# A change to a kernel

A Trainium2 kernel in raw Bass. Each change is traced through the code before it is run; then its result is given, and at the end why.

## The inputs

From the reference program:

~~~python
D_MODEL = 2048
BATCH = 1
SEQ = 256
DEPTH = 2
HEAD_DIM = 64
A_Q_HEADS = D_MODEL // (2 * HEAD_DIM)
A_KV_HEADS = 2
A_WINDOW = 128
B_HEADS = D_MODEL // (2 * HEAD_DIM)
C_HEADS = D_MODEL // HEAD_DIM
C_PAIRS = ((128, 1), (512, 4), (2048, 16))
BLOCK = 128
D_FF = ((8 * D_MODEL // 3 + 255) // 256) * 256
N_EVEN = (DEPTH + 1) // 2
N_ODD = DEPTH // 2
EVEN_IN = (A_Q_HEADS + 2 * A_KV_HEADS + 3 * B_HEADS) * HEAD_DIM
EVEN_OUT = (A_Q_HEADS + B_HEADS) * HEAD_DIM
ODD_IN = 3 * C_HEADS * HEAD_DIM
ODD_OUT = C_HEADS * HEAD_DIM
RMS_EPS = 1e-6
kernel_name = 'hybrid_swa_sink_stickbreak_dilated'
_drawn_inputs = setup_inputs
def setup_inputs(seed: int = 0) -> dict:
    key = jax.random.key(seed)
    ks = jax.random.split(key, 15)
    def normal(k, shape, scale):
        return jax.random.normal(k, shape, jnp.float32) * scale
    out_scale = (2.0 * DEPTH) ** -0.5
    return {
        'x': normal(ks[0], (BATCH, SEQ, D_MODEL), 1.0),
        'attn_norm': 1.0 + normal(ks[1], (DEPTH, D_MODEL), 0.1),
        'ffn_norm': 1.0 + normal(ks[2], (DEPTH, D_MODEL), 0.1),
        'even_w_in': normal(ks[3], (N_EVEN, D_MODEL, EVEN_IN), D_MODEL ** -0.5),
        'even_q_norm': 1.0 + normal(ks[4], (N_EVEN, HEAD_DIM), 0.1),
        'even_k_norm': 1.0 + normal(ks[5], (N_EVEN, HEAD_DIM), 0.1),
        'even_sinks': normal(ks[6], (N_EVEN, A_Q_HEADS), 0.5),
        'even_w_out': normal(ks[7], (N_EVEN, EVEN_OUT, D_MODEL), EVEN_OUT ** -0.5 * out_scale),
        'odd_w_in': normal(ks[8], (N_ODD, D_MODEL, ODD_IN), D_MODEL ** -0.5),
        'odd_q_norm': 1.0 + normal(ks[9], (N_ODD, HEAD_DIM), 0.1),
        'odd_k_norm': 1.0 + normal(ks[10], (N_ODD, HEAD_DIM), 0.1),
        'odd_w_out': normal(ks[11], (N_ODD, ODD_OUT, D_MODEL), ODD_OUT ** -0.5 * out_scale),
        'ffn_w_gate': normal(ks[12], (DEPTH, D_MODEL, D_FF), D_MODEL ** -0.5),
        'ffn_w_up': normal(ks[13], (DEPTH, D_MODEL, D_FF), D_MODEL ** -0.5),
        'ffn_w_down': normal(ks[14], (DEPTH, D_FF, D_MODEL), D_FF ** -0.5 * out_scale),
    }
def setup_inputs(seed=0):
    import zlib
    import numpy as np
    out = dict(_drawn_inputs(seed))
    spreads = {}
    factors = {'even_q_norm': 6.21,
     'even_k_norm': 5.646,
     'even_sinks': 23.683,
     'odd_q_norm': 4.162,
     'odd_k_norm': 4.096}
    for name, (base, spread) in spreads.items():
        noise = np.random.default_rng([zlib.crc32(name.encode()), seed]).standard_normal(out[name].shape)
        drawn = base * np.exp(spread * noise) if base else spread * noise
        out[name] = __import__('jax').numpy.asarray(drawn.astype(out[name].dtype))
    for name, factor in factors.items():
        out[name] = (out[name] * factor).astype(out[name].dtype)
    return out
~~~

## The kernel

This version passes the check below. Parts that the changes do not touch are left out, as marked.

~~~python
from contextlib import ExitStack, contextmanager
import numpy as np
import concourse.bass as bass
from concourse import mybir
F32 = mybir.dt.float32
F32R = mybir.dt.float32r
ALU = mybir.AluOpType
ACT = mybir.ActivationFunctionType
AX_X = mybir.AxisListType.X
P = 128
HD = 64
GROUP = 8
NB = 512
CHUNK = 4 * NB
HALF = CHUNK // 2
RAW = 4
SPLIT = 4
AHEAD = 3
EPS = 1e-6
NEG = -1e30
PLAIN_Q, PLAIN_K = -1, -2
S384 = 3 * P
PAIRS = GROUP // 2
FOUR = (0, 1, 2, 3)
GROUPS_A = ((4, 7, 10, 13, 16, 19, 22, 25, 28, 31, 34), (0, 1, 2, 3, None, 4, 5, 6, 7))
FIRST_B = ((38, 41, 44, 47, 50, 53), FOUR)
SLOTS24 = ((1, 5, 9, 13, 17, 21), FOUR)
class Count:
    def __init__(self):
        self.c, self.per, self.i = 0, 0, None
    def past(self, n):
        return self.i is not None or self.c >= n
    def value(self, more=0, unit=1):
        at = (self.c + more) * unit
        return at if self.i is None else self.i * (self.per * unit) + at
    def slot(self, ring, more=0):
        assert self.per % ring == 0
        return (self.c + more) % ring
    def turn(self, ring, more=0, plus=0, unit=1):
        at = ((self.c + more) // ring + plus) * unit
        return at if self.i is None else self.i * (self.per // ring * unit) + at
class Counts:
    def __init__(self):
        self.half = Count()
        self.chunk = Count()
        self.x = Count()
        self.xT = Count()
        self.rms = Count()
        self.norm = Count()
        self.qkT = Count()
        self.pair = Count()
        self.hT = Count()
        self.kt = Count()
        self.sets = [Count(), Count()]
    @contextmanager
    def loop(self, eng, rounds, sets=(0, 0), **per):
        known = {"half": self.half, "chunk": self.chunk, "norm": self.norm, "qkT": self.qkT, "pair": self.pair,
                 "hT": self.hT, "kt": self.kt}
        every = [(v, per.get(k, 0)) for k, v in known.items()] + list(zip(self.sets, sets))
        start = [v.c for v, _ in every]
        with eng.Fori(0, rounds) as i:
            for v, k in every:
                v.i, v.per = (i, k) if k else (None, 0)
            yield i
            for (v, k), c in zip(every, start):
                assert v.c == c + k, (v.c, c, k)
                v.i, v.c, v.per = None, c + rounds * k, 0
def steps_at(slots, k, kind):
    at, pairs = slots
    out = []
    for i, t in enumerate(at):
        qk, mid, pv = (pairs[v] if 0 <= v < len(pairs) else None for v in (i, i - 1, i - 2))
        gone = sum(v is not None for v in pairs[:max(i - 2, 0)])
        if t == k:
            last = [("qk", qk, gone), ("hi", pv, gone)]
            out += [("mid", mid, gone), ("pv", pv, gone)] + (last if kind == "stick" else last[::-1])
        if t + 1 == k:
            out += [("scale", qk, gone), ("lo", pv, gone)]
    return [step for step in out if step[1] is not None]
def make_constants(n_a, n_c):
# ... lines 81 to 88 left out
    parts = {
# ... lines 90 to 96 left out
        "slopes": np.tile(np.concatenate([2.0 ** (-8.0 * np.arange(1, n_a + 1) / n_a),
# ... lines 98 to 102 left out
def decoder_kernel(nc, widths, x_in, attn_norm, ffn_norm, even_w_in, even_q_norm, even_k_norm, even_sinks,
                   even_w_out, odd_w_in, odd_q_norm, odd_k_norm, odd_w_out, w_gate, w_up, w_down,
                   consts, c_mask_in, out):
    _, SEQ, D = x_in.shape
    FF = w_gate.shape[2]
    MT = SEQ // P
    KT = D // P
    JB = D // NB
    FB = FF // NB
    FK = FF // P
    NA = even_sinks.shape[1]
    NC = D // HD
    CG = NC // GROUP
    assert MT == 2 and KT == 16 and JB == 4 and NA == 2 * GROUP and FF % NB == 0
    AQ, AK = NA * HD, 2 * HD
# ... lines 118 to 121 left out
    BIG = ("minus_dist", "a_mask", "b_keep", "b_mask", "tri", "ones")
    CONSTS = len(widths) - 1 - len(BIG) + 8 + 1
    HALVES = 4 + 8 * 8 + 2 * 4 * 8 + 3 * CG * 8 + 2 * (2 * FB * 8 + FK * 2)
    BQ = AQ + 2 * AK
    with ExitStack() as ctx:
        def sb(name, shape, dt, stack=ctx):
            return stack.enter_context(nc.sbuf_tensor(name, shape, dt))
        def sem(name):
            return ctx.enter_context(nc.semaphore(name))
# ... lines 131 to 137 left out
        with ExitStack() as s1:
            stage_hi = sb("stage_hi", [P, 4, SEQ], F32R, s1)
            stage_lo = sb("stage_lo", [P, 4, SEQ], F32R, s1)
            hT = sb("hT", [P, FK, SEQ], F32, s1)
            silu_g = sb("silu_g", [P, MT, NB], F32, s1)
            hid = sb("hid", [P, MT, NB], F32, s1)
        oT_hi = sb("oT_hi", [P, KT, SEQ], F32R)
        oT_lo = sb("oT_lo", [P, KT, SEQ], F32R)
        q_nat = sb("q_nat", [P, MT, NB], F32)
        k_nat = sb("k_nat", [P, MT, NB], F32)
        v_nat = sb("v_nat", [P, MT, NB], F32)
        qT = sb("qT", [P, 4, SEQ], F32)
        kT = sb("kT", [P, 4, SEQ], F32)
        sq = sb("sq", [P, MT, NB], F32)
        s_buf = sb("s_buf", [P, 2, S384], F32)
        p_buf = sb("p_buf", [P, 2, S384], F32)
        t_buf = sb("t_buf", [P, 2, S384], F32)
        c = {n: sb(n, [P, w], F32) for n, w in widths.items()}
        ident = c["ident"]
        gains = sb("gains", [P, 2 * 2 * KT], F32)
        qk_gain = sb("qk_gain", [P, 4], F32)
        sinks = sb("sinks", [P, NA], F32)
        sumsq = sb("sumsq", [P, MT, JB], F32)
        msq = sb("msq", [P, MT], F32)
# ... lines 162 to 169 left out
        acc = [ctx.enter_context(nc.psum_tensor(f"acc{i}", [P, NB], F32)) for i in range(4)]
        work_all = ctx.enter_context(nc.psum_tensor("work", [P, 4, NB], F32))
        work = [work_all[:, i, :] for i in range(4)]
# ... lines 173 to 182 left out
        acc_free = [sem(f"acc_free{i}") for i in range(2)]
# ... lines 184 to 201 left out
        pt_ready = sem("pt_ready")
        log_ready = sem("log_ready")
        mid_ready = sem("mid_ready")
        o_done = sem("o_done")
        ohi_ready = sem("ohi_ready")
        oT_ready = sem("oT_ready")
        hT_done = sem("hT_done")
        hT_ready = sem("hT_ready")
        shi_ready = sem("shi_ready")
        slo_ready = sem("slo_ready")
        abs_ready = sem("abs_ready")
        exp_ready = sem("exp_ready")
        sum_made = sem("sum_made")
# ... lines 215 to 225 left out
        def xT_banks(j, pair):
            return (work[0:2], work[2:4], acc[0:2])[j % 2 if pair is None else pair]
        def heads_view(t):
            return t.rearrange("p m (h d) -> p (m h) d", d=HD)
        k_dup = k_nat[:, 0, :].rearrange("p (m n) -> p m n", m=MT)
        def score_banks(j, kind):
            b0 = 0 if kind == "soft" else 2 * (j % 2)
            return work_all[:, b0:b0 + 2, 0:S384]
        def out_banks(j, kind):
            b0 = 2 if kind == "soft" else 2 * (j % 2)
            return work_all[:, b0:b0 + 2, S384:NB]
        def both(t):
            return t.unsqueeze(1).broadcast_to([P, 2, S384])
        def taken_out(eng, n):
            for free, taken in zip(acc_free, n.sets):
                if taken.past(1):
                    eng.wait_ge(free, taken.value())
        def walk(eng, e):
# ... lines 244 to 246 left out
            def half(**what):
                e.half(**what)
                n.half.c += 1
            def evacuate(dst, acc_set):
                e.evacuate(dst, acc_set)
                n.sets[acc_set].c += 1
            def xT(gain, j, needs=None, pair=None):
                e.xT(gain, j, needs, pair)
                n.xT.c += 1
            def norm_b(t):
                e.norm_b(t)
                n.norm.c += 1
            def qkT(src, dst, gain):
                e.qkT(src, dst, gain)
                n.qkT.c += 1
            def attend(slots, k, kind, kt0, layer_c=None, kv=None):
                for what, j, gone in steps_at(slots, k, kind):
                    e.attend(what, j, gone, kind, kt0, layer_c, kv)
                if k == slots[0][-1] + 1:
                    n.pair.c += sum(v is not None for v in slots[1])
            def block(acc_set, src=(xT_hi, xT_lo), extra=None, first=False, added=None):
                x0 = n.xT.c // JB * JB if n.xT.c % JB else n.xT.c - JB
                for k in range(8):
                    half(src=src, kts=(2 * k, 2 * k + 1), acc_set=acc_set, start=k == 0, stop=k == 7,
                         needs=(xT_ready, x0 + k // 2 + 1) if first else None, added=added)
                    if extra:
                        extra(k)
            def residual(banks):
                e.residual(banks)
                n.x.c += 1
            def down_residual(j, behind=0):
                e.down_residual(j, behind)
                n.x.c += 1
            def rms(step):
                if 0 <= step < JB:
                    e.squares(step)
                if step == JB:
                    e.rms()
                    n.rms.c += 1
# ... lines 286 to 309 left out
            def feed_forward(layer):
                x0 = n.x.c
                def with_gate(k):
                    if k == 1:
                        xT(2 + layer, 3, x0)
                    rms(k - 2)
                block(0, extra=with_gate, first=True, added=x0 - 1)
                e.gate(0)
                n.sets[0].c += 1
                block(1, added=x0)
                e.up(1)
                n.sets[1].c += 1
                def hidden(j):
                    e.hidden(j)
                    n.hT.c += 1
                def ff_block(j, extra=None):
                    block(0, extra=lambda k: hidden(j) if k == 2 else None)
                    e.gate(0)
                    n.sets[0].c += 1
                    block(1, extra=extra)
                    e.up(1)
                    n.sets[1].c += 1
                def stage(kt, slot):
                    e.stage(kt, slot)
                    n.kt.c += 1
                with n.loop(eng, FB - 2, half=16, sets=(1, 1), hT=1) as j:
                    ff_block(j)
                ff_block(FB - 2, lambda k: stage(0, 0) if k == 5 else None)
                def rows(at, tiles=4, start=False):
                    for t in range(tiles):
                        half(down=0, stage=t, start=start and t == 0)
                        if start and t == 0:
                            hidden(FB - 1)
                        stage(at + t + 1, (t + 1) % 4)
                        half(down=1, stage=t, start=start and t == 0)
                rows(0, start=True)
                with n.loop(eng, FK // 4 - 2, half=8, kt=4) as j:
                    rows(j * 4 + 4)
                rows(FK - 4, tiles=2)
                x0 = n.x.c
                stage(FK - 1, 3)
                half(down=0, stage=2, staged_since=1)
# ... lines 352 to 375 left out
            def with_a_queries(k):
                rms(k + 1)
                if k == 3:
                    e.evacuate_kv(1)
                    n.sets[1].c += 1
                if k == 4:
                    norm_a(k_dup)
                if k == 6:
                    norm_b(k_dup)
# ... lines 385 to 424 left out
            def with_queries(k):
                if k == 0:
                    down_residual(3, 1)
                if k == 1:
                    xT(1, 2, x0, pair=1)
                if k == 3:
                    xT(1, 3, x0 + 1, pair=0)
                rms(k - 2)
# ... lines 433 to 442 left out
                def at(t):
                    attend(SLOTS24, t, "soft", g * 4, slope0)
                    if t in (11, 19):
                        norm_a(q_nat if t == 11 else k_nat)
                    if t in (14, 22):
                        norm_b(q_nat if t == 14 else k_nat)
                    if t == 21:
                        qkT(q_nat, qT, 2)
# ... lines 451 to 460 left out
            feed_forward(1)
        def nothing(*args, **named):
            return None
        class Steps:
            def __init__(self, begin=nothing, first_split=nothing, half=nothing, evacuate=nothing,
                         evacuate_kv=nothing, xT=nothing, norm_a=nothing, norm_b=nothing, qkT=nothing,
                         attend=nothing, partial=nothing, residual=nothing, down_residual=nothing,
                         squares=nothing, rms=nothing, gate=nothing, up=nothing, hidden=nothing, stage=nothing):
                self.n, self.begin, self.first_split = None, begin, first_split
                self.half, self.evacuate, self.evacuate_kv, self.xT = half, evacuate, evacuate_kv, xT
                self.norm_a, self.norm_b, self.qkT, self.attend = norm_a, norm_b, qkT, attend
                self.partial, self.residual, self.down_residual = partial, residual, down_residual
                self.squares, self.rms = squares, rms
                self.gate, self.up, self.hidden, self.stage = gate, up, hidden, stage
        block = ctx.enter_context(nc.Block())
        @block.sync
        def _(sp):
            n = Counts()
            def chunk(src, tiles=None):
                if n.chunk.past(RAW):
                    sp.wait_ge(lo_ready, n.chunk.value(1 - RAW, unit=2))
                s = n.chunk.slot(RAW)
                dst = raw[:, s, :]
                if tiles:
                    dst = dst.rearrange("p (t n) -> p t n", t=tiles)
                sp.dma_start(dst, src).then_inc(raw_loaded[s], 16)
                n.chunk.c += 1
            def columns(w, cols, which=range(KT // 4)):
                wv = w.rearrange("(c t p) n -> c p t n", t=4, p=P)
                for k in which:
                    chunk(wv[k][:, :, cols], 4)
            def out_projection(w):
                for which in (range(3), [3]):
                    for j in range(JB):
                        columns(w, slice(j * NB, (j + 1) * NB), which)
            def feed_forward(layer):
                with n.loop(sp, FB, chunk=8) as j:
                    columns(w_gate[layer], bass.ds(j * NB, NB))
                    columns(w_up[layer], bass.ds(j * NB, NB))
                with n.loop(sp, FK // 4 - 1, chunk=4) as j:
                    for t in range(4):
                        chunk(w_down[layer][bass.ds(j * (4 * P) + t * P, P), :])
                for t in (FK - 4, FK - 3):
                    chunk(w_down[layer][t * P:(t + 1) * P, :])
                rest = w_down[layer][(FK - 2) * P:, :].rearrange("(t p) n -> p t n", p=P)
                for b in range(2):
                    chunk(rest[:, :, b * HALF:(b + 1) * HALF], 2)
# ... lines 508 to 538 left out
        def _(pool):
            def begin():
                for name in widths:
                    if name not in BIG and name != "ident":
                        pool.dma_start(c[name][:, :],
                                       consts[:, OFF[name]:OFF[name] + widths[name]]).then_inc(const_loaded, 16)
                for col, g in enumerate((even_q_norm, even_k_norm, odd_q_norm, odd_k_norm)):
                    for r in range(2):
                        pool.dma_start(qk_gain[r * HD:(r + 1) * HD, col:col + 1],
                                       g.rearrange("a d -> d a")).then_inc(const_loaded, 16)
                pool.dma_start(sinks[:, :], even_sinks[0:1, :].broadcast_to([P, NA])).then_inc(const_loaded, 16)
                pool.wait_ge(const_loaded, 16 * CONSTS)
            def rms():
                pool.wait_ge(msq_ready, e.n.rms.value(1))
                pool.tensor_tensor(rstd[:, :], msq[:, :], c["half"][:, 0:MT], ALU.pow).then_inc(rstd_ready, 1)
            def norm_b(t):
                pool.wait_ge(hsum_ready, e.n.norm.value(1))
                w = GROUP if t is k_dup else MT * GROUP
                pool.tensor_tensor(hrstd[:, 0:w], hsum[:, 0:w], c["half"][:, 0:w], ALU.pow).then_inc(hrstd_ready, 1)
            e = Steps(begin=begin, rms=rms, norm_b=norm_b)
            walk(pool, e)
        @block.scalar
        def _(act):
            def split(more):
                n = e.n
                if n.half.i is None and n.half.c + more >= HALVES:
                    return
                s, r = n.half.slot(SPLIT, more), n.half.slot(2 * RAW, more)
                act.wait_ge(raw_loaded[r // 2], n.half.turn(2 * RAW, more, plus=1, unit=16))
                if n.half.i is not None or n.half.c + more >= SPLIT:
                    act.wait_ge(half_used, n.half.value(more + 1 - SPLIT))
                act.activation(w_hi[:, s, :], raw[:, r // 2, (r % 2) * HALF:(r % 2 + 1) * HALF],
                               ACT.Copy).then_inc(hi_ready, 1)
            def begin():
                for r, g in ((0, attn_norm), (2 * KT, ffn_norm)):
                    act.dma_start(s_buf[r:r + 2 * KT, 0, 0:P],
                                  g.rearrange("l (t p) -> (l t) p", p=P)).then_inc(gain_loaded, 16)
                act.preload_act_table_set("natural_log_exp_and_others")
                act.wait_ge(gainT_done, 1)
                act.activation(gains[:, :], work[3][:, 0:4 * KT], ACT.Copy).then_inc(gains_ready, 1)
                act.wait_ge(gains_ready, 1)
            def evacuate(dst, acc_set):
                n = e.n
                act.wait_ge(half_used, n.half.value())
                act.wait_ge(rstd_ready, n.rms.value())
                if dst is v_nat:
                    act.wait_ge(o_done, n.pair.value())
                elif n.qkT.past(1):
                    act.wait_ge(qkT_done, n.qkT.value())
                for m in range(MT):
                    last = act.activation(dst[:, m, :], acc[2 * acc_set + m][:, :], ACT.Copy, scale=rstd[:, m:m + 1])
                last.then_inc(acc_free[acc_set], 1)
            def evacuate_kv(acc_set):
                act.wait_ge(half_used, e.n.half.value())
                act.wait_ge(rstd_ready, 1)
                for m in range(MT):
                    for g in range(2):
                        for r in range(2):
                            act.activation(k_dup[:, m, (2 * g + r) * HD:(2 * g + r + 1) * HD],
                                           acc[2 * acc_set + m][:, g * HD:(g + 1) * HD], ACT.Copy,
                                           scale=rstd[:, m:m + 1])
                    last = act.activation(v_nat[:, m, 0:AK], acc[2 * acc_set + m][:, AK:2 * AK], ACT.Copy,
                                          scale=rstd[:, m:m + 1])
                last.then_inc(acc_free[acc_set], 1)
            def xT_high(gain, j, needs, pair):
                act.wait_ge(xT_done, e.n.xT.value(1))
                for t in range(4):
                    kt = 4 * j + t
                    last = act.activation(xT_hi[:, kt, :],
                                          xT_banks(j, pair)[t // 2][:, (t % 2) * SEQ:(t % 2 + 1) * SEQ],
                                          ACT.Copy, scale=gains[:, gain * KT + kt:gain * KT + kt + 1])
                last.then_inc(xhi_ready, 1)
            def squares(j):
                n = e.n
                if n.rms.c == 0:
# ... lines 614 to 616 left out
                if n.rms.c or j:
                    act.wait_ge(sumsq_ready, n.rms.c * JB + j)
                for m in range(MT):
                    waste = (t_buf, p_buf)[m][:, :, :].rearrange("p a b -> p (a b)")[:, 0:NB]
                    last = act.activation(waste, x[:, m, j * NB:(j + 1) * NB], ACT.Square,
                                          accum_out=sumsq[:, m, j:j + 1])
                last.then_inc(sumsq_ready, 1)
            def qkT(src, dst, gain):
                act.wait_ge(qkT_done, e.n.qkT.value(1))
                if e.n.qkT.c == 0 and e.n.qkT.i is None:
                    act.wait_ge(qgain_made, 1)
                banks = work[2:4] if dst is kT else work[0:2]
                if src is k_dup:
                    banks = banks[0:1]
                scale = {PLAIN_Q: HD ** -0.5, PLAIN_K: 1.0}[gain] if gain < 0 else qk_gain[:, gain:gain + 1]
                for b, bank in enumerate(banks):
                    last = act.activation(dst[:, 2 * b:2 * b + 2, :].rearrange("p a b -> p (a b)"), bank[:, :],
                                          ACT.Copy, scale=scale)
                last.then_inc(qkT_ready, 1)
            def attend(what, j, gone, kind, kt0, slope, kv):
                n = e.n
                pair = n.pair.value(j + 1)
                before = n.pair.value(j) if n.pair.past(1) or j else None
                if what == "hi":
                    act.wait_ge(o_done, pair)
                    dst = oT_hi[:, bass.ds(kt0 + j, 1), :].rearrange("p a (m q) -> p (a m) q", m=MT)
                    act.activation(dst, out_banks(j, kind), ACT.Copy).then_inc(ohi_ready, 1)
                if (what, kind) == ("mid", "soft"):
                    act.wait_ge(mid_done, pair)
                    if before is not None:
                        act.wait_ge(o_done, before)
                    act.activation(t_buf[:, :, :], work_all[:, 2:4, 0:S384], ACT.Copy).then_inc(pt_ready, 1)
                if (what, kind) == ("mid", "stick"):
                    act.wait_ge(s_ready, pair)
                    act.activation(p_buf[:, :, :], p_buf[:, :, :], ACT.Exp).then_inc(pt_ready, 1)
                if (what, kind) == ("qk", "soft"):
                    act.wait_ge(s_ready, pair)
                    if before is not None:
                        act.wait_ge(mid_done, before)
                    for b in range(2):
                        for m, (lo, hi) in enumerate(((0, P), (P, S384))):
                            last = act.activation(p_buf[:, b, lo:hi], s_buf[:, b, lo:hi], ACT.Exp,
                                                  bias=nmax[:, b, m:m + 1], accum_out=den[:, b, m:m + 1])
                        if kv is not None:
                            at = slope + 2 * j + b
                            last = act.activation(sink_e[:, b, :], nmax[:, b, :], ACT.Exp, bias=sinks[:, at:at + 1])
                    last.then_inc(p_made, 1)
                if (what, kind) == ("qk", "stick"):
                    act.wait_ge(s_done, pair)
                    act.wait_ge(mid_ready, before)
                    k = pair - NA // 2
                    act.activation(s_buf[:, :, :], score_banks(j, kind), ACT.Abs).then_inc(abs_ready, 1)
                    act.wait_ge(abs_ready, k)
                    act.activation(s_buf[:, :, :], s_buf[:, :, :], ACT.Exp, scale=-1.0).then_inc(exp_ready, 1)
                    act.wait_ge(exp_ready, k)
                    act.activation(s_buf[:, :, :], s_buf[:, :, :], ACT.Ln, bias=1.0).then_inc(log_ready, 1)
            def gate(acc_set):
                n = e.n
                act.wait_ge(half_used, n.half.value())
                act.wait_ge(rstd_ready, n.rms.value())
                if n.sets[1].past(1):
                    act.wait_ge(acc_free[1], n.sets[1].value())
                for m in range(MT):
                    last = act.activation(silu_g[:, m, :], acc[2 * acc_set + m][:, :], ACT.Silu,
                                          scale=rstd[:, m:m + 1])
                last.then_inc(acc_free[acc_set], 1)
            def hidden(j):
                act.wait_ge(hT_done, e.n.hT.value(1))
                for b in range(2):
                    last = act.activation(hT[:, bass.ds(j * 4 + 2 * b, 2), :].rearrange("p a b -> p (a b)"),
                                          work[2 + b][:, :], ACT.Copy)
                last.then_inc(hT_ready, 1)
            def stage(kt, t):
                n = e.n
                act.wait_ge(hT_ready, n.hT.value())
                if n.kt.past(4):
                    act.wait_ge(half_used, n.half.value(-4))
                act.activation(stage_hi[:, t, :], hT[:, bass.ds(kt, 1), :].rearrange("p a b -> p (a b)"),
                               ACT.Copy).then_inc(shi_ready, 1)
            e = Steps(begin=begin, first_split=split, half=lambda **w: split(AHEAD), evacuate=evacuate,
                      evacuate_kv=evacuate_kv, xT=xT_high, squares=squares, qkT=qkT, attend=attend,
                      gate=gate, hidden=hidden, stage=stage)
            walk(act, e)
        @block.vector
        def _(dve):
            def split(more):
                n = e.n
                if n.half.i is None and n.half.c + more >= HALVES:
                    return
                s, r = n.half.slot(SPLIT, more), n.half.slot(2 * RAW, more)
                dve.wait_ge(hi_ready, n.half.value(more + 1))
                dve.tensor_tensor(w_lo[:, s, :], raw[:, r // 2, (r % 2) * HALF:(r % 2 + 1) * HALF],
                                  w_hi[:, s, :].bitcast(F32), ALU.subtract).then_inc(lo_ready, 1)
            def first_split(k):
                if k < AHEAD - 1:
                    split(k)
            def evacuate_kv(acc_set):
                dve.wait_ge(const_loaded, 16 * CONSTS)
                for col in (0, 2):
                    last = dve.tensor_scalar(qk_gain[:, col:col + 1], qk_gain[:, col:col + 1], HD ** -0.5, None,
                                             ALU.mult)
                last.then_inc(qgain_made, 1)
            def xT_low(gain, j, needs, pair):
                dve.wait_ge(xhi_ready, e.n.xT.value(1))
                for t in range(4):
                    kt = 4 * j + t
                    last = dve.scalar_tensor_tensor(
                        out=xT_lo[:, kt, :], in0=xT_banks(j, pair)[t // 2][:, (t % 2) * SEQ:(t % 2 + 1) * SEQ],
                        scalar=gains[:, gain * KT + kt:gain * KT + kt + 1], in1=xT_hi[:, kt, :].bitcast(F32),
                        op0=ALU.mult, op1=ALU.subtract)
                last.then_inc(xT_ready, 1)
            def rms():
                k = e.n.rms.value(1)
                dve.wait_ge(sumsq_ready, k * JB)
                dve.tensor_reduce(msq[:, :], sumsq[:, :, :], AX_X, ALU.add).then_inc(sum_made, 1)
                dve.wait_ge(sum_made, k)
                dve.tensor_scalar(msq[:, :], msq[:, :], 1.0 / D, EPS, ALU.mult, ALU.add).then_inc(msq_ready, 1)
            def norm_a(t):
                k = e.n.norm.value(1)
                v = heads_view(t)
                w = v.shape[1]
                sqv = sq[:, :, :].rearrange("p m n -> p (m n)")[:, 0:w * HD].rearrange("p (h d) -> p h d", d=HD)
                taken_out(dve, e.n)
                dve.tensor_tensor(sqv, v, v, ALU.mult).then_inc(sq_made, 1)
                dve.wait_ge(sq_made, k)
                dve.tensor_reduce(hsum[:, 0:w], sqv, AX_X, ALU.add).then_inc(hsum_made, 1)
                dve.wait_ge(hsum_made, k)
                dve.tensor_scalar(hsum[:, 0:w], hsum[:, 0:w], 1.0 / HD, EPS, ALU.mult, ALU.add).then_inc(hsum_ready, 1)
            def norm_b(t):
                v = heads_view(t)
                w = v.shape[1]
                dve.wait_ge(hrstd_ready, e.n.norm.value(1))
                dve.tensor_tensor(v, v, hrstd[:, 0:w].unsqueeze(2).broadcast_to([P, w, HD]),
                                  ALU.mult).then_inc(normed, 1)
            def attend(what, j, gone, kind, kt0, slope, kv):
                n = e.n
                pair = n.pair.value(j + 1)
# ... lines 754 to 772 left out
                        last = dve.scalar_tensor_tensor(out=s_buf[:, b, :], in0=c["minus_dist"][:, :],
                                                        scalar=c["slopes"][:, at], in1=work[b][:, 0:S384],
                                                        op0=ALU.mult, op1=ALU.add)
# ... lines 776 to 817 left out
            def partial(banks, j):
                n = e.n
                dve.wait_ge(half_used, n.half.value())
                dve.wait_ge(sumsq_ready, n.rms.value(unit=JB))
                for m in range(MT):
                    xs = x[:, m, j * NB:(j + 1) * NB]
                    last = dve.tensor_tensor(xs, banks[m][:, :], xs, ALU.add)
                last.then_inc(acc_free[j % 2], 1)
            def residual(banks):
                n = e.n
                j = n.x.c % JB
                dve.wait_ge(half_used, n.half.value())
                for s in range(2):
                    dve.wait_ge(acc_free[s], n.sets[s].value())
                for m in range(MT):
                    xs = x[:, m, j * NB:(j + 1) * NB]
                    last = dve.tensor_tensor(xs, banks[m][:, :], xs, ALU.add)
                last.then_inc(x_ready, 1)
            def down_residual(j, behind):
                n = e.n
                final = n.x.c >= 3 * JB
                halves = n.x.c // (2 * JB) * 2 + j // 2
                dve.wait_ge(sumsq_ready, n.rms.value(unit=JB))
                for m in range(MT):
                    at = MT * (j % 2) + m
# ... lines 843 to 851 left out
                    last.then_inc(x_ready, 1)
            def up(acc_set):
                n = e.n
                dve.wait_ge(half_used, n.half.value())
                dve.wait_ge(acc_free[0], n.sets[0].value())
                if n.hT.past(1):
                    dve.wait_ge(hT_done, n.hT.value())
                for m in range(MT):
                    last = dve.scalar_tensor_tensor(out=hid[:, m, :], in0=acc[2 * acc_set + m][:, :],
                                                    scalar=rstd[:, m:m + 1], in1=silu_g[:, m, :],
                                                    op0=ALU.mult, op1=ALU.mult)
                last.then_inc(acc_free[acc_set], 1)
            def stage(kt, t):
                dve.wait_ge(shi_ready, e.n.kt.value(1))
                dve.tensor_tensor(stage_lo[:, t, :], hT[:, bass.ds(kt, 1), :].rearrange("p a b -> p (a b)"),
                                  stage_hi[:, t, :].bitcast(F32), ALU.subtract).then_inc(slo_ready, 1)
            e = Steps(first_split=first_split, half=lambda **w: split(AHEAD - 1), evacuate_kv=evacuate_kv, xT=xT_low,
                      rms=rms, norm_a=norm_a, norm_b=norm_b, attend=attend, partial=partial,
                      residual=residual, down_residual=down_residual, up=up, stage=stage)
            walk(dve, e)
        @block.tensor
        def _(pe):
            def begin():
                pe.wait_ge(gain_loaded, 16 * 3)
                pe.transpose(work[3][:, 0:4 * KT], s_buf[0:4 * KT, 0, 0:P],
                             ident[0:4 * KT, 0:4 * KT]).then_inc(gainT_done, 1)
            def three(out_ps, x_hi, x_lo, wh, wl, start, stop):
                pe.matmul(out_ps, x_hi, wh, start=start, stop=False)
                pe.matmul(out_ps, x_hi, wl, start=False, stop=False)
                return pe.matmul(out_ps, x_lo, wh, start=False, stop=stop)
            def half(src=None, kts=None, acc_set=None, start=False, stop=False, width=NB, needs=None,
                     added=None, down=None, stage=None, staged_since=0):
                n = e.n
                s = n.half.slot(SPLIT)
                pe.wait_ge(lo_ready, n.half.value(1))
                if down is None:
                    if start and n.sets[acc_set].past(1):
                        pe.wait_ge(acc_free[acc_set], n.sets[acc_set].value())
                    if start and added is not None:
                        pe.wait_ge(x_ready, added)
                    if needs is not None:
                        pe.wait_ge(*needs)
                    for a, kt in enumerate(kts):
                        wh, wl = (w[:, s, a * width:(a + 1) * width] for w in (w_hi, w_lo))
                        for m in range(MT):
                            rows = slice(m * P, (m + 1) * P)
                            last = three(acc[2 * acc_set + m][:, 0:width], src[0][:, kt, rows], src[1][:, kt, rows],
                                         wh, wl, start and a == 0, stop and a == len(kts) - 1)
                else:
                    if down == 0:
                        pe.wait_ge(slo_ready, n.kt.value(-staged_since))
                    if start:
                        pe.wait_ge(acc_free[down], n.sets[down].value())
                    for b in (1, 0) if start else (0, 1):
                        if start and (down, b) == (1, 0):
                            pe.wait_ge(hT_ready, n.hT.value())
                        wh, wl = (w[:, s, b * NB:(b + 1) * NB] for w in (w_hi, w_lo))
                        for m in range(MT):
                            rows = slice(m * P, (m + 1) * P)
                            last = three(down_bank[2 * down + b][m][:, :], stage_hi[:, stage, rows],
                                         stage_lo[:, stage, rows], wh, wl, start, stop)
                            if stop and (b, m) != (1, MT - 1):
                                last.then_inc(sums_done, 1)
                last.then_inc(half_used, 1)
            def four_by_two(src, banks, tiles=4):
                for t in range(tiles):
                    for m in range(MT):
                        at = (t % 2) * SEQ + m * P
                        last = pe.transpose(banks[t // 2][:, at:at + P], src(m, t), ident[:, :])
                return last
            def xT(gain, j, needs, pair):
                n = e.n
                if needs is None:
                    pe.wait_ge(x_loaded[j], 32)
                else:
                    pe.wait_ge(x_ready, needs)
                if n.xT.c >= 2:
                    pe.wait_ge(xT_ready, n.xT.c - 1)
                if n.xT.c == 1:
                    pe.wait_ge(gains_ready, 1)
                four_by_two(lambda m, t: x[:, m, (4 * j + t) * P:(4 * j + t + 1) * P],
                            xT_banks(j, pair)).then_inc(xT_done, 1)
            def qkT(src, dst, gain):
                n = e.n
                if gain < 0:
                    taken_out(pe, n)
                else:
                    pe.wait_ge(normed, n.norm.value())
                if dst is kT and n.pair.past(1):
                    pe.wait_ge(oT_ready, n.pair.value())
                banks = work[2:4] if dst is kT else work[0:2]
                four_by_two(lambda m, t: src[:, m, t * P:(t + 1) * P], banks,
                            2 if src is k_dup else 4).then_inc(qkT_done, 1)
            def hidden(j):
                n = e.n
                pe.wait_ge(acc_free[1], n.sets[1].value())
                if n.hT.past(1):
                    pe.wait_ge(hT_ready, n.hT.value())
                four_by_two(lambda m, t: hid[:, m, t * P:(t + 1) * P], work[2:4]).then_inc(hT_done, 1)
            def attend(what, j, gone, kind, kt0, slope, kv):
                n = e.n
                pair = n.pair.value(j + 1)
                rows = [slice(b * HD, (b + 1) * HD) for b in range(2)]
                if what == "pv":
                    pe.wait_ge(pt_ready, pair)
                    if n.pair.past(1) or j:
                        pe.wait_ge(oT_ready, n.pair.value(j))
                    pt, o = t_buf if kind == "soft" else p_buf, out_banks(j, kind)
                    for k, m, first, stop in ((0, 1, True, False), (0, 0, True, True), (1, 1, False, True)):
                        for b in range(2):
                            h = 2 * (j % 4) + b if kv is None else j // 4
                            last = pe.matmul(o[rows[b], m, :], v_nat[:, k, h * HD:(h + 1) * HD],
                                             pt[:, b, (k + m) * P:(k + m + 1) * P], start=first, stop=stop)
                    last.then_inc(o_done, 1)
                if (what, kind) == ("mid", "soft"):
                    pe.wait_ge(mid_ready, pair)
                    if n.pair.past(1) or j:
                        pe.wait_ge(pt_ready, n.pair.value(j))
                    if n.pair.past(1) or gone:
                        pe.wait_ge(oT_ready, n.pair.value(gone))
                    for b in range(2):
                        for k in range(3):
                            last = pe.transpose(work[2 + b][:, k * P:(k + 1) * P], p_buf[:, b, k * P:(k + 1) * P],
                                                ident[:, :])
                    last.then_inc(mid_done, 1)
                if (what, kind) == ("mid", "stick"):
                    pe.wait_ge(mid_ready, pair)
                    pe.wait_ge(oT_ready, n.pair.value(gone))
                    banks = score_banks(j, kind)
                    for b in range(2):
                        pe.matmul(banks[:, b, :], c["tri"][:, :], t_buf[:, b, :], start=False, stop=False,
                                  skip_group_check=True)
                        last = pe.matmul(banks[:, b, P:SEQ], c["ones"][:, :], t_buf[:, b, SEQ:S384], start=False,
                                         stop=True, skip_group_check=True)
                    last.then_inc(mid_done, 1)
                if what == "qk" and j % PAIRS == 0:
                    pe.wait_ge(qkT_ready, n.qkT.value())
                    taken_out(pe, n)
                if (what, kind) == ("qk", "soft"):
                    key = j if kv is None else j // 4
                    for m, (lo, hi) in ((1, (P, S384)), (0, (0, P))):
                        for b in range(2):
                            last = pe.matmul(work[b][:, lo:hi], qT[rows[b], j % 4, m * P:(m + 1) * P],
                                             kT[rows[b], key, 0:hi - lo], start=True, stop=True)
                    last.then_inc(s_done, 1)
                if (what, kind) == ("qk", "stick"):
                    banks = score_banks(j, kind)
                    for b in range(2):
                        pe.matmul(banks[:, b, 0:SEQ], kT[rows[b], j, 0:P], qT[rows[b], j, :], start=True, stop=False,
                                  skip_group_check=True)
                    for b in range(2):
                        last = pe.matmul(banks[:, b, SEQ:S384], kT[rows[b], j, P:SEQ], qT[rows[b], j, P:SEQ],
                                         start=False, stop=False, skip_group_check=True)
                    last.then_inc(s_done, 1)
            e = Steps(begin=begin, half=half, xT=xT, qkT=qkT, hidden=hidden, attend=attend)
            walk(pe, e)
_INS = ['x', 'attn_norm', 'ffn_norm', 'even_w_in', 'even_q_norm', 'even_k_norm', 'even_sinks', 'even_w_out',
        'odd_w_in', 'odd_q_norm', 'odd_k_norm', 'odd_w_out', 'ffn_w_gate', 'ffn_w_up', 'ffn_w_down']
def kernel(**inputs):
    import numpy as _np
    import concourse.bacc as _bacc
# ... lines 1013 to 1017 left out
    for name, a in [(name, inputs[name]) for name in _INS] + [('consts', consts), ('c_mask', c_mask)]:
        a = _np.ascontiguousarray(a)
        arrays[f"in_{name}_dram"] = a
        args.append(nc.dram_tensor(f"in_{name}_dram", a.shape, _mybir.dt.from_np(a.dtype), kind="ExternalInput").ap())
    args.append(nc.dram_tensor("out_0_dram", inputs['x'].shape, _mybir.dt.float32, kind="ExternalOutput").ap())
# ... lines 1023 to 1026 left out
~~~

## The check

Each version is built for the chip and then run in the instruction-level simulator with its race detector on. The run must end, and the outputs must be finite and agree with the reference within bounds. A version can fail by a data race, a semaphore race, a deadlock, NaN or inf, wrong values, a read of memory that it has not written, or a refusal by the build. The simulator fills memory that was never written with NaN and refuses most reads of bytes that still belong to an earlier tile.

## Change 1, to the kernel above

~~~diff
--- before.py
+++ after.py
@@ -4,6 +4,7 @@
 from concourse import mybir
 F32 = mybir.dt.float32
 F32R = mybir.dt.float32r
+U16 = mybir.dt.uint16
 ALU = mybir.AluOpType
 ACT = mybir.ActivationFunctionType
 AX_X = mybir.AxisListType.X
@@ -141,6 +142,8 @@
             hT = sb("hT", [P, FK, SEQ], F32, s1)
             silu_g = sb("silu_g", [P, MT, NB], F32, s1)
             hid = sb("hid", [P, MT, NB], F32, s1)
+            words = sb("words", [P, 2, MT, NB], U16, s1)
+            wordsT = sb("wordsT", [P, 2, 4, SEQ], U16, s1)
         oT_hi = sb("oT_hi", [P, KT, SEQ], F32R)
         oT_lo = sb("oT_lo", [P, KT, SEQ], F32R)
         q_nat = sb("q_nat", [P, MT, NB], F32)
@@ -205,7 +208,8 @@
         o_done = sem("o_done")
         ohi_ready = sem("ohi_ready")
         oT_ready = sem("oT_ready")
-        hT_done = sem("hT_done")
+        words_ready = sem("words_ready")
+        wordsT_loaded = sem("wordsT_loaded")
         hT_ready = sem("hT_ready")
         shi_ready = sem("shi_ready")
         slo_ready = sem("slo_ready")
@@ -319,11 +323,16 @@
                 block(1, added=x0)
                 e.up(1)
                 n.sets[1].c += 1
-                def hidden(j):
-                    e.hidden(j)
-                    n.hT.c += 1
+                def hidden(j, k):
+                    if k == 1:
+                        e.hidden_words()
+                    if k == 3:
+                        e.hidden_turn()
+                    if k == 7:
+                        e.hidden(j)
+                        n.hT.c += 1
                 def ff_block(j, extra=None):
-                    block(0, extra=lambda k: hidden(j) if k == 2 else None)
+                    block(0, extra=lambda k: hidden(j, k))
                     e.gate(0)
                     n.sets[0].c += 1
                     block(1, extra=extra)
@@ -338,10 +347,12 @@
                 def rows(at, tiles=4, start=False):
                     for t in range(tiles):
                         half(down=0, stage=t, start=start and t == 0)
-                        if start and t == 0:
-                            hidden(FB - 1)
+                        if start:
+                            hidden(FB - 1, 2 * t)
                         stage(at + t + 1, (t + 1) % 4)
                         half(down=1, stage=t, start=start and t == 0)
+                        if start:
+                            hidden(FB - 1, 2 * t + 1)
                 rows(0, start=True)
                 with n.loop(eng, FK // 4 - 2, half=8, kt=4) as j:
                     rows(j * 4 + 4)
@@ -465,13 +476,15 @@
             def __init__(self, begin=nothing, first_split=nothing, half=nothing, evacuate=nothing,
                          evacuate_kv=nothing, xT=nothing, norm_a=nothing, norm_b=nothing, qkT=nothing,
                          attend=nothing, partial=nothing, residual=nothing, down_residual=nothing,
-                         squares=nothing, rms=nothing, gate=nothing, up=nothing, hidden=nothing, stage=nothing):
+                         squares=nothing, rms=nothing, gate=nothing, up=nothing, hidden_words=nothing,
+                         hidden_turn=nothing, hidden=nothing, stage=nothing):
                 self.n, self.begin, self.first_split = None, begin, first_split
                 self.half, self.evacuate, self.evacuate_kv, self.xT = half, evacuate, evacuate_kv, xT
                 self.norm_a, self.norm_b, self.qkT, self.attend = norm_a, norm_b, qkT, attend
                 self.partial, self.residual, self.down_residual = partial, residual, down_residual
                 self.squares, self.rms = squares, rms
                 self.gate, self.up, self.hidden, self.stage = gate, up, hidden, stage
+                self.hidden_words, self.hidden_turn = hidden_words, hidden_turn
         block = ctx.enter_context(nc.Block())
         @block.sync
         def _(sp):
@@ -680,12 +693,16 @@
                     last = act.activation(silu_g[:, m, :], acc[2 * acc_set + m][:, :], ACT.Silu,
                                           scale=rstd[:, m:m + 1])
                 last.then_inc(acc_free[acc_set], 1)
-            def hidden(j):
-                act.wait_ge(hT_done, e.n.hT.value(1))
-                for b in range(2):
-                    last = act.activation(hT[:, bass.ds(j * 4 + 2 * b, 2), :].rearrange("p a b -> p (a b)"),
-                                          work[2 + b][:, :], ACT.Copy)
-                last.then_inc(hT_ready, 1)
+            def hidden_turn():
+                n = e.n
+                act.wait_ge(words_ready, n.hT.value(1))
+                if n.hT.past(1):
+                    act.wait_ge(hT_ready, n.hT.value())
+                act.nop(nofuse=True)
+                for w in range(2):
+                    for m in range(MT):
+                        act.dma_start_transpose(wordsT[:, w, :, m * P:(m + 1) * P],
+                                                words[:, w, m, :]).then_inc(wordsT_loaded, 16)
             def stage(kt, t):
                 n = e.n
                 act.wait_ge(hT_ready, n.hT.value())
@@ -695,7 +712,7 @@
                                ACT.Copy).then_inc(shi_ready, 1)
             e = Steps(begin=begin, first_split=split, half=lambda **w: split(AHEAD), evacuate=evacuate,
                       evacuate_kv=evacuate_kv, xT=xT_high, squares=squares, qkT=qkT, attend=attend,
-                      gate=gate, hidden=hidden, stage=stage)
+                      gate=gate, hidden_turn=hidden_turn, stage=stage)
             walk(act, e)
         @block.vector
         def _(dve):
@@ -855,19 +872,37 @@
                 dve.wait_ge(half_used, n.half.value())
                 dve.wait_ge(acc_free[0], n.sets[0].value())
                 if n.hT.past(1):
-                    dve.wait_ge(hT_done, n.hT.value())
+                    dve.wait_ge(words_ready, n.hT.value())
                 for m in range(MT):
                     last = dve.scalar_tensor_tensor(out=hid[:, m, :], in0=acc[2 * acc_set + m][:, :],
                                                     scalar=rstd[:, m:m + 1], in1=silu_g[:, m, :],
                                                     op0=ALU.mult, op1=ALU.mult)
                 last.then_inc(acc_free[acc_set], 1)
+            def hidden_words():
+                n = e.n
+                dve.wait_ge(acc_free[1], n.sets[1].value())
+                if n.hT.past(1):
+                    dve.wait_ge(wordsT_loaded, n.hT.value(unit=4 * 16))
+                pairs = hid[:, :, :].rearrange("p m n -> p (m n)").bitcast(U16).rearrange("p (n w) -> p n w", w=2)
+                for w in range(2):
+                    last = dve.tensor_copy(words[:, w, :, :].rearrange("p m n -> p (m n)"), pairs[:, :, w])
+                last.then_inc(words_ready, 1)
+            def hidden(j):
+                n = e.n
+                dve.wait_ge(wordsT_loaded, n.hT.value(1, unit=4 * 16))
+                pairs = hT[:, bass.ds(j * 4, 4), :].rearrange("p a q -> p (a q)").bitcast(U16)
+                for w in range(2):
+                    last = dve.tensor_copy(pairs.rearrange("p (n w) -> p n w", w=2)[:, :, w],
+                                           wordsT[:, w, :, :].rearrange("p a q -> p (a q)"))
+                last.then_inc(hT_ready, 1)
             def stage(kt, t):
                 dve.wait_ge(shi_ready, e.n.kt.value(1))
                 dve.tensor_tensor(stage_lo[:, t, :], hT[:, bass.ds(kt, 1), :].rearrange("p a b -> p (a b)"),
                                   stage_hi[:, t, :].bitcast(F32), ALU.subtract).then_inc(slo_ready, 1)
             e = Steps(first_split=first_split, half=lambda **w: split(AHEAD - 1), evacuate_kv=evacuate_kv, xT=xT_low,
                       rms=rms, norm_a=norm_a, norm_b=norm_b, attend=attend, partial=partial,
-                      residual=residual, down_residual=down_residual, up=up, stage=stage)
+                      residual=residual, down_residual=down_residual, up=up, hidden_words=hidden_words,
+                      hidden=hidden, stage=stage)
             walk(dve, e)
         @block.tensor
         def _(pe):
@@ -902,9 +937,7 @@
                         pe.wait_ge(slo_ready, n.kt.value(-staged_since))
                     if start:
                         pe.wait_ge(acc_free[down], n.sets[down].value())
-                    for b in (1, 0) if start else (0, 1):
-                        if start and (down, b) == (1, 0):
-                            pe.wait_ge(hT_ready, n.hT.value())
+                    for b in range(2):
                         wh, wl = (w[:, s, b * NB:(b + 1) * NB] for w in (w_hi, w_lo))
                         for m in range(MT):
                             rows = slice(m * P, (m + 1) * P)
@@ -942,12 +975,6 @@
                 banks = work[2:4] if dst is kT else work[0:2]
                 four_by_two(lambda m, t: src[:, m, t * P:(t + 1) * P], banks,
                             2 if src is k_dup else 4).then_inc(qkT_done, 1)
-            def hidden(j):
-                n = e.n
-                pe.wait_ge(acc_free[1], n.sets[1].value())
-                if n.hT.past(1):
-                    pe.wait_ge(hT_ready, n.hT.value())
-                four_by_two(lambda m, t: hid[:, m, t * P:(t + 1) * P], work[2:4]).then_inc(hT_done, 1)
             def attend(what, j, gone, kind, kt0, slope, kv):
                 n = e.n
                 pair = n.pair.value(j + 1)
@@ -1003,7 +1030,7 @@
                         last = pe.matmul(banks[:, b, SEQ:S384], kT[rows[b], j, P:SEQ], qT[rows[b], j, P:SEQ],
                                          start=False, stop=False, skip_group_check=True)
                     last.then_inc(s_done, 1)
-            e = Steps(begin=begin, half=half, xT=xT, qkT=qkT, hidden=hidden, attend=attend)
+            e = Steps(begin=begin, half=half, xT=xT, qkT=qkT, attend=attend)
             walk(pe, e)
 _INS = ['x', 'attn_norm', 'ffn_norm', 'even_w_in', 'even_q_norm', 'even_k_norm', 'even_sinks', 'even_w_out',
         'odd_w_in', 'odd_q_norm', 'odd_k_norm', 'odd_w_out', 'ffn_w_gate', 'ffn_w_up', 'ffn_w_down']
~~~

### Trace

1. The diff, in order.
 - `U16` is added.
 - `words` [P,2,2,512] and `wordsT` [P,2,4,256] join the `s1` stack.
 - `hT_done` goes; `words_ready` and `wordsT_loaded` come.
 - The walk's `hidden` is spread over k=1, 3 and 7 of a block, and over `rows(0, start=True)` for the last block.
 - `Steps` gains two names.
 - ACT loses its PSUM copy and issues four `dma_start_transpose` calls.
 - DVE splits `hid` into 16-bit words and joins them into `hT`.
 - PE loses `hidden`, and with it the `hT_ready` wait at the first down matmul.

2. Semaphore counts. Each hidden block gives `words_ready` +1, `wordsT_loaded` 4×16=64 and `hT_ready` +1. DVE's `hidden` waits `n.hT.value(1, unit=4 * 16)`: 64 for the first block, 6×64=384 for the sixth, 11×64=704 for the layer's last (FB=11), and on to 1408 in layer 1. Every increment issued up to that point is needed, so no partial count satisfies the wait. The next block's transposes cannot be issued until `words_ready` moves, after this wait has passed. The warning in the Trainium skill's DMA page about two transfers filling one count is met by waiting for the total.

3. Buffer reuse. Does DVE refill `words` while a transpose still reads it? `hidden_words` waits `wordsT_loaded` at the previous total, so all earlier reads have ended. Does a transpose overwrite `wordsT` under DVE's join? ACT waits `hT_ready` at the previous count first. `up` rewrites `hid` only after `words_ready`, and `hidden_words` waits `acc_free[1]` for `up`'s completion. These three edges close the ring.

4. Progress. In a middle trip DVE posts words at k=1, ACT issues at k=3, and DVE waits at k=7. Before k=3 ACT's `split(3)` needs `half_used` up to the current half count, and PE needs only `lo_ready` values already provided by DVE's splits, which run two halves ahead. For the last block, `rows` gives 2t and 2t+1 for t=0..3, which is 0..7: words at 1, turn at 3, join at 7. Its stages read kt=1..4, written by blocks 0 and 1, already counted. No cycle appears.

5. The removed PE wait. It protected work banks 2 and 3 while ACT copied transposed `hid` out of them. That copy is gone. The earlier user of those banks, `xT(2 + layer, 3, x0)`, is followed by matmuls waiting for `xT_ready` through the fourth block, so its readers have finished. The allocation of `down_bank` is left out, but no printed new access uses PSUM.

6. Operands. Transposes go out on ACT, use a 2-byte type, write SBUF, and have offsets in multiples of 256 bytes. The DMA page names HWDGE, a 2-byte dtype and 32-byte alignment; all hold, and only one stream transposes. `words[q,w,m,t*128+p]` goes to `wordsT[p,w,t,m*128+q]`, the order of the old four-by-two transpose. A 16-bit integer is below 2^24, so VectorE's fp32 path preserves it. Nothing objectionable here.

7. Where do the two new tensors lie? They are allocated inside `with ExitStack() as s1:`, which closes before `oT_hi = sb(...)`. The closing frees that space for what follows. Could it be separate space instead? The printed indexing gives 16384 bytes for `x`, 16384 each for `xT_hi` and `xT_lo`, 32768 for `raw`, and 16384 each for `w_hi` and `w_lo`: 114688. Adding both the `s1` set and the later set (66560 before constants) would exceed the usable 208 KiB, so the passing kernel depends on overlay.

8. Offsets from the start of the overlay, with FF=5632 and FK=44.
 - `s1`: `stage_hi` 0–4096, `stage_lo` –8192, `hT` (44×256×4=45056) –53248, `silu_g` –57344, `hid` –61440. New: `words` (4096 bytes) –65536, `wordsT` 65536–69632.
 - Later set: `oT_hi` –16384, `oT_lo` –32768, `q_nat`, `k_nat`, `v_nat`, `qT`, `kT` and `sq` at 4096 each –57344, `s_buf` (3072) –60416, `p_buf` –63488, `t_buf` –66560, then `c = {n: sb(n, [P, w], F32) ...}` from 66560.

 Formerly `s1` ended at 61440, inside `p_buf`. Now `wordsT` covers the final 1024 bytes of `t_buf` and the first 3072 bytes of the constants.

9. Do `words` and `t_buf`/`p_buf` collide in time? Attention and `squares` use those before the gate's `rstd`, and later uses follow the `hT_ready` and stage chain. The overlap with scratch is therefore phased and harmless. Constants are different: `begin` loads the small ones once, and no printed line loads any again.

10. Which constants are hit? The order of `parts` is partly left out. Printed facts narrow it: 3072 bytes are 768 fp32 columns, whereas `ident` takes 128 and `minus_dist` 384. `ident` is needed by layer 1's `xT` and `qkT`, `half` by its norms, and `slopes` and `minus_dist` by the biased scores. `tri` is read by the stick-breaking branch only. Harm is escaped only if the leading 768 columns all belong to arrays finished with after layer 0 or written again before their next read. This cannot be settled from the printed lines, but a dictionary leading with `ident` or `minus_dist` is the likelier reading.

11. What lands there? `wordsT[:,0]` occupies 65536–67584 and holds low halves of fp32 products. Thus the first 1024 bytes of constants become pairs of low mantissa words. Read as fp32, roughly one in 256 has exponent 255, a NaN or inf, and many others are enormous. The following 2048 bytes hold pairs of high halves. With 128 partitions × 256 low-word columns, about 128 such non-finite patterns are expected per write.

12. Is it reported as a race first? Layer 0's PE reads of constants precede `half_used`, `gate`, `up`, `words_ready` and the DMA. Layer 1's reads follow `wordsT_loaded`, `hT_ready`, the stages and `slo_ready`. The destructive write is ordered on both sides, so the printed chain gives corrupted contents rather than an unordered pair.

13. Weighing: the semaphore protocol and operands close; the overlay does not. Layer 0's feed-forward is expected to overwrite constants that layer 1 reads, putting NaN or inf into its transposes or scores. Merely wrong finite values are a weaker second; a pass would require the unseen constant order to put dead arrays first.

Verdict before the run: it produces NaN or inf (chance of passing: 13 in 100).

### Result

The version read memory that it had not written, or went out of bounds.

~~~text
RuntimeError: Attempt to read data for sbuf tensor minus_dist (id: 31) accessed memory that's potentially conflicting with
  - wordsT (line 129, 
~~~

## Trying a fix

Steps 7 to 10 found this: `wordsT` runs 3072 bytes past `t_buf` into constants, and `minus_dist` (id 31) is the one read. Line 129 is likely the `return` in `sb`; the message is cut there. `words` can instead take `silu_g`'s bytes, idle from `up` until the next `gate`.

~~~diff
--- before.py
+++ after.py
@@ -141,7 +141,8 @@
             stage_lo = sb("stage_lo", [P, 4, SEQ], F32R, s1)
             hT = sb("hT", [P, FK, SEQ], F32, s1)
-            silu_g = sb("silu_g", [P, MT, NB], F32, s1)
+            with ExitStack() as s2:
+                silu_g = sb("silu_g", [P, MT, NB], F32, s2)
+            words = sb("words", [P, 2, MT, NB], U16, s1)
             hid = sb("hid", [P, MT, NB], F32, s1)
-            words = sb("words", [P, 2, MT, NB], U16, s1)
             wordsT = sb("wordsT", [P, 2, 4, SEQ], U16, s1)
         oT_hi = sb("oT_hi", [P, KT, SEQ], F32R)
@@ -690,4 +691,6 @@
                 if n.sets[1].past(1):
                     act.wait_ge(acc_free[1], n.sets[1].value())
+                if n.hT.past(1):
+                    act.wait_ge(wordsT_loaded, n.hT.value(unit=4 * 16))
                 for m in range(MT):
                     last = act.activation(silu_g[:, m, :], acc[2 * acc_set + m][:, :], ACT.Silu,
~~~

`words` and `silu_g` share 53248–57344, and `wordsT` ends at 65536, below the constants at 66560. `hidden_words` already waits for `up`, the last reader of `silu_g`; the new wait holds `gate` until all four transposes have read `words`. ACT issued those at k=3, so no cycle forms. The new risk is an ordering slip in the shared bytes or at the tail of `p_buf`. A second fault in layer 1, hidden so far, weighs more. Chance of passing: 80 in 100.

The patched version passed the check.

The run passed, which confirms that the shared bytes and the overlay's new end satisfy the simulator; the patched version was not run on a chip. The patch cures the fault: `wordsT` now stops 1024 bytes short of the constants. It gives up letting `gate` write `silu_g` while the transposes are still in flight. The feared layer 1 fault did not appear. Both hunks were tested together, so the run does not prove the `wordsT_loaded` wait alone.

## Why change 1 failed

The deciding rule is the check's: most reads are refused when their bytes now belong to another tensor. Before the change, `s1` ended at 61440, inside `p_buf`, so it overlapped only buffers rewritten before each use. A chip would be harmed too: the code's transposes overwrite the distances with halves of fp32 words (not run). `minus_dist` is in `BIG`, so `begin` on the pool engine does not load it and its load is in left-out lines; that nothing reloads it before the refused read is inferred from the message.

The trace in hindsight. The cause was reached, but the stop is a refused read of `minus_dist`, not the non-finite value that step 13 predicted. Steps 7 and 8 decided it, and their offsets recount exactly. Step 13's "putting NaN or inf into its transposes or scores" is false as the reported failure: the simulator refused the read first. Step 10's order of `parts` rested on left-out lines and a guess. The message settles that `minus_dist` lies under `wordsT`, and makes `ident` there unlikely, since layer 1's transposes would read it earlier. The 128 non-finite patterns per write in step 11 are an estimate that no run shows. Step 1 misplaces the removed `hT_ready` wait: `(down, b) == (1, 0)` puts it inside the second down half, not at the first down matmul. Step 4's "PE needs only `lo_ready` values" is false as well: a block's first half also waits for `acc_free`, which the previous `gate` or `up` supplies. Nothing in the result turned on either. The trace named no second fault, and the patched version showed none.

To carry over. When a tensor is added to a scope that closes early and whose space is reused, add up both sides of the overlay in bytes, and check that the enlarged side does not reach data that is read later without being written again first, such as constants loaded once.
